# Transformer block with sparse and latent attention, modulation and gated FFN

A Trainium2 kernel in Tile, and a series of changes to it. Each change is traced through the code, then its result is given.

The kernel computes one block for 512 tokens of width 1024: modulated norm and projections, eight heads each of compressed-plus-causal attention and of latent attention, output projection, and a gated feed-forward part. TensorE multiplies float32r operands that `split` has divided into a rounded part and a residual, so `mm3` needs three matmuls per product; ScalarE rounds and exponentiates, VectorE subtracts, masks and reduces. `load_w` and `gemv` stream weights from DRAM by DMA through the rotating `wr` slots, and `load_w` splits them into `wh` and `wl` tiles. Long-lived tiles rotate through tagged slots such as `ml`, and matmul results through tagged PSUM banks. The framework derives every semaphore from the tile accesses, and a slot passes on when the last reader of its old tile is done.

## The inputs

The reference program's inputs, by name, type and shape:

~~~text
x: float32 [1, 512, 1024]
c: float32 [1, 1024]
w_ada: float32 [1, 1024, 6144]
b_ada: float32 [1, 6144]
attn_norm: float32 [1, 1024]
ffn_norm: float32 [1, 1024]
w_in: float32 [1, 1024, 5336]
nsa_q_norm: float32 [1, 128]
nsa_kc_norm: float32 [1, 128]
nsa_ks_norm: float32 [1, 128]
nsa_kw_norm: float32 [1, 128]
cmp_k_pe: float32 [1, 32, 128]
cmp_k_w1: float32 [1, 4096, 256]
cmp_k_w2: float32 [1, 256, 128]
cmp_v_pe: float32 [1, 32, 128]
cmp_v_w1: float32 [1, 4096, 256]
cmp_v_w2: float32 [1, 256, 128]
mla_cq_norm: float32 [1, 384]
mla_ckv_norm: float32 [1, 256]
w_uq: float32 [1, 384, 1536]
w_ukv: float32 [1, 256, 2048]
mla_q_norm: float32 [1, 192]
mla_k_norm: float32 [1, 192]
w_o: float32 [1, 1024, 1024]
w_up: float32 [1, 1024, 5632]
w_conv: float32 [1, 3, 5632]
b_conv: float32 [1, 5632]
w_down: float32 [1, 2816, 1024]
~~~

## The kernel

This version passes the check below. Parts that the changes do not touch are left out, as marked.

~~~python
from contextlib import ExitStack
import numpy as np
import concourse.bass as bass
import concourse.tile as tile
from concourse import mybir
from concourse._compat import with_exitstack
from concourse.masks import make_identity
F32 = mybir.dt.float32
F32R = mybir.dt.float32r
BF16 = mybir.dt.bfloat16
AF = mybir.ActivationFunctionType
ALU = mybir.AluOpType
AX = mybir.AxisListType
P = 128
S = 512
D = 1024
NT = S // P
KD = D // P
HD = 128
EPS = 1e-6
NEG = -1e30
BIG_F = 3e38
DFF = 2816
NF = DFF // P
O_Q, O_KC, O_VC, O_KS, O_VS, O_KW, O_VW = 0, 1024, 1280, 1536, 1792, 2048, 2304
O_NG, O_CQ, O_CKV, O_KR, O_BG = 2560, 2584, 2968, 3224, 3288
QK = 192
TABW = 1665
RD = 64
LATE = (0, 1, 1, 1, 2, 2, 2, 3, 3, 4, 5, 6, 7, 8, 9, 9, 9)
X_ACT = ((0, 0, 1, 1), (1, 1, 1, 1))
# ... lines 32 to 38 left out
):
# ... lines 40 to 43 left out
    const = ctx.enter_context(tc.tile_pool(name="const", bufs=1))
    big = ctx.enter_context(tc.tile_pool(name="big", bufs=1))
    wp = ctx.enter_context(tc.tile_pool(name="wp", bufs=1))
    pj = ctx.enter_context(tc.tile_pool(name="pj", bufs=1))
    sm = ctx.enter_context(tc.tile_pool(name="sm", bufs=4))
    ps = ctx.enter_context(tc.tile_pool(name="ps", bufs=2, space=bass.MemoryType.PSUM))
    W_PRIO = [-50]
    def priority(offset):
        def deco(fn):
            def run(*a, **k):
                with tc.high_priority(offset=offset()):
                    return fn(*a, **k)
            return run
        return deco
    BANKS = {"S": 2, "T": 2, "O": 1, "G": 2, "F": 1}
    def bank(tag):
        return ps.tile([P, 512], F32, name="ps" + tag, tag=tag, bufs=BANKS[tag])
    BIG = {"hT": 16, "U": 8, "KV": 6, "KS": 2, "cq": 10, "q": 4, "ml": 12}
    def slot(tag, name, dtype=F32):
        n = 544 if tag == "KS" else 512
        return big.tile([P, n], dtype, name=name, tag=tag, bufs=BIG[tag])
    def f(ap):
        return ap.bitcast(F32)
    def split(hi, lo, src):
        act.activation(hi, src, AF.Copy)
        vec.tensor_sub(lo, src, f(hi))
    def mm(o, lhsT, rhs, start, stop, pin=False):
        ins = pe.matmul(o, lhsT, rhs, start=start, stop=stop, skip_group_check=True)
        if pin:
            tc.keep_in_program_order(ins)
    def mm3(o, ah, al, bh, bl, start, stop, pin=False):
        mm(o, ah, bh, start, False, pin)
        mm(o, ah, bl, False, False, pin)
        mm(o, al, bh, False, stop, pin)
    def raw_unit():
        return wp.tile([P, 512], F32, name="wr", tag="wr", bufs=5)
    @priority(lambda: W_PRIO[0])
    def load_w(segs, k0, kk, raw=None, tag=None):
        n = sum(g[2] for g in segs)
        assert kk * n <= 512
        raw = raw_unit() if raw is None else raw
        if tag:
            wh, wl = slot(tag, "wh", F32R), slot(tag, "wl", F32R)
        else:
            wh = wp.tile([P, 512], F32R, name="wh", tag="wh", bufs=4)
            wl = wp.tile([P, 512], F32R, name="wl", tag="wl", bufs=4)
        rv, hv, lv = (a[:, :kk * n].rearrange("p (k n) -> p k n", k=kk) for a in (raw, wh, wl))
        at = 0
        for src, c0, m in segs:
            dma(rv[:, :, at:at + m],
                src[k0 * P:(k0 + kk) * P, c0:c0 + m].rearrange("(k p) n -> p k n", p=P))
            at += m
        split(wh[:, :kk * n], wl[:, :kk * n], raw[:, :kk * n])
        return hv, lv
    def gemv_step(acc, w, k, init):
        if k == 0 and init:
            vec.tensor_scalar(acc, w, csil[:, 0:1], None, op0=ALU.mult)
        else:
            vec.scalar_tensor_tensor(acc, w, csil[:, k:k + 1], acc, op0=ALU.mult, op1=ALU.add)
    def gemv(acc, c0, init, ks=range(KD)):
        for k in ks:
            w = raw_unit()
            dma(w, w_ada[k * P:(k + 1) * P, c0:c0 + 512])
            gemv_step(acc, w, k, init)
    def rstd(o, ss, n, shape):
        ms = sm.tile(list(shape), F32, name="ms", tag="ms")
        vec.tensor_scalar(ms, ss, 1.0 / n, EPS, op0=ALU.mult, op1=ALU.add)
        nh = neghalf[:shape[0]]
        nh = nh.to_broadcast(list(shape)) if len(shape) == 2 else nh.unsqueeze(2).to_broadcast(list(shape))
        pool.tensor_tensor(o, ms, nh, op=ALU.pow)
    ident = const.tile([P, P], F32, name="ident")
    make_identity(nc, ident)
    neghalf = const.tile([P, 1], F32, name="neghalf")
    vec.memset(neghalf, -0.5)
    one = pj.tile([P, 512], F32, name="one", tag="t1")[:, 0:P]
    vec.memset(one, 1.0)
    onesr = const.tile([P, P], F32R, name="onesr")
    vec.tensor_copy(onesr, one)
    ones = f(onesr)
    fold = const.tile([P, 64], F32, name="fold")
# ... lines 124 to 127 left out
    colA = const.tile([P, 64], F32, name="colA")
    colB = const.tile([P, 76], F32, name="colB")
    gcol = const.tile([P, 1], F32, name="gcol")
    qcol = const.tile([P, 1], F32, name="qcol")
    csil = const.tile([P, KD], F32, name="csil")
    cw = const.tile([P, 4, 2 * NF], F32, name="cw")
    pe_t = colB[:, 12:76]
    mA = const.tile([P, KD], F32, name="mA")
    mS = const.tile([P, KD], F32, name="mS")
    fA = const.tile([P, KD], F32, name="fA")
    fS = const.tile([P, KD], F32, name="fS")
    maskr = const.tile([P, 512], BF16, name="maskr")
    tabs = const.tile([P, TABW], F32, name="tabs")
    CT, ST = tabs[:, 0:512], tabs[:, 512:1024]
# ... lines 142 to 145 left out
    rowg = const.tile([P, 384], F32, name="rowg")
    g_mk, g_mq = rowg[:, 0:RD], rowg[:, RD:2 * RD]
    g_k = rowg[:, P:3 * P].rearrange("p (a d) -> p a d", a=2)
    gates = const.tile([P, 24, NT], F32, name="gates")
    krr = const.tile([P, NT, RD], F32, name="krr")
    krp = const.tile([P, NT, 2, RD], F32, name="krp")
    sskr = const.tile([P, NT], F32, name="sskr")
    kch = const.tile([P, 64], F32R, name="kch")
    kcl = const.tile([P, 64], F32R, name="kcl")
    vc3 = const.tile([96, 2, HD], F32R, name="vc3")
    hTh, hTl = [], []
    cqT, ckvT = [], []
    def gemm256(segs, post, tag="G", side=None, per=0):
        lh, ll = hTh, hTl
        bs = [bank(tag), bank(tag)]
        for u in range(4):
            wh, wl = load_w(segs, 2 * u, 2)
            for kk in range(2):
                k = 2 * u + kk
                for t in range(NT):
                    ts = slice(t * P, (t + 1) * P)
                    mm3(bs[t // 2][:, (t % 2) * 256:(t % 2 + 1) * 256], lh[k][:, ts], ll[k][:, ts],
                        wh[:, kk, :], wl[:, kk, :], t % 2 == 0 and k == 0, k == KD - 1)
            for _ in range(per):
                next(side, None)
        for th in range(2):
            post(th, bs[th])
    def rope_2x2(b, th, gain, m, name, C_t, S_t):
        qg = pj.tile([P, 512], F32, name=name, tag="qg")
        vec.tensor_mul(qg.rearrange("p (t e) -> p t e", t=m), b.rearrange("p (t e) -> p t e", t=m), gain)
        a1 = pj.tile([P, 512], F32, name="a1", tag="t1")
        a2 = pj.tile([P, 512], F32, name="a2", tag="t2")
# ... lines 178 to 187 left out
        vec.tensor_add(a1, a1, a2)
        return a1
    def sumsq(b, dst):
        n = b.shape[-1]
        sq = pj.tile([P, QK], F32, name="sq", tag="sqs")
        act.activation(sq[:, 0:n], b, AF.Square, accum_out=dst)
    KV = {}
    def kv_group(g, s1=None, s2=None, tag="G"):
# ... lines 196 to 204 left out
        def post_k(th, b):
# ... lines 206 to 210 left out
            s4 = sm.tile([P, 4], F32, name="s4")
            for i in range(4):
                sumsq(b[:, i * HD:(i + 1) * HD], s4[:, i:i + 1])
            r4 = sm.tile([P, 4], F32, name="r4")
# ... lines 215 to 217 left out
            kn = pj.tile([P, 512], F32, name="kn", tag="qg")
# ... lines 219 to 229 left out
        V = KV[g][1]
        def post_v(th, b):
            vh, vl = slot("KV", f"Vh{th}", F32R), slot("KV", f"Vl{th}", F32R)
            split(vh, vl, b)
            V.append((vh, vl))
        gemm256([(w_in, O_VS + g * P, P), (w_in, O_VW + g * P, P)], post_v, "G", s2, 4 if s2 else 0)
    NQ = {}
    def q_head(h):
# ... lines 238 to 243 left out
        qg = pj.tile([P, 512], F32, name="qgT", tag="qg")
        act.activation(qg, b, AF.Copy, scale=qcol)
        sq = pj.tile([P, 512], F32, name="sqT", tag="t1")
# ... lines 247 to 250 left out
        rq = sm.tile([P, NT], F32, name="rq", tag="rq")
        rstd(rq, sb[:, 0:NT], HD, [P, NT])
        a2 = pj.tile([P, 512], F32, name="a2", tag="t2")
        vec.tensor_mul(a2[0:64, :], qg[64:128, :], ST[64:128, :])
        vec.tensor_mul(a2[64:128, :], qg[0:64, :], ST[0:64, :])
        a1 = pj.tile([P, 512], F32, name="a1", tag="t1")
# ... lines 257 to 260 left out
        nrq = sm.tile([P, NT], F32, name="nrq", tag="nrq")
        vec.tensor_scalar(nrq, rq, -1.0, None, op0=ALU.mult)
        NQ[h] = (qh, ql, rq, nrq)
    MQ = {}
    def mla_q_pair(p):
        qnh = [slot("ml", f"qnh{i}", F32R) for i in range(2)]
        qnl = [slot("ml", f"qnl{i}", F32R) for i in range(2)]
        qst = [slot("ml", f"qst{i}", F32R) for i in range(2)]
        ss = sm.tile([P, 2, NT], F32, name="ssm", tag="ssm")
        rq = sm.tile([P, 2, NT], F32, name="rm", tag="rm")
        sl = [load_w([(w_uq, p * 384, 384)], k, 1) for k in range(3)]
        for th in range(2):
            qn = pj.tile([P, 2, 2, HD], F32, name="qn", tag="qn")
            qr = pj.tile([P, 2, 2, RD], F32, name="qr", tag="qr")
            for tt in range(2):
                t = 2 * th + tt
                ts = slice(t * P, (t + 1) * P)
                b = bank("G")
                for k in range(3):
                    wh, wl = sl[k]
                    mm3(b[:, 0:384], cqT[k][0][:, ts], cqT[k][1][:, ts], wh[:, 0, :], wl[:, 0, :],
                        k == 0, k == 2)
                bv = b[:, 0:384].rearrange("p (h e) -> p h e", h=2)
                for h in range(2):
                    sumsq(bv[:, h, :], ss[:, h, t:t + 1])
                act.activation(qn[:, tt], bv[:, :, 0:HD], AF.Copy)
                vec.tensor_mul(qr[:, tt], bv[:, :, HD:QK], g_mq[:, None, :].to_broadcast([P, 2, RD]))
            a12 = pj.tile([P, 512], F32, name="a12", tag="t1")
            a1, a2 = a12[:, 0:256], a12[:, 256:512]
            cv = mC[:, 2 * th:2 * th + 2, :].unsqueeze(2).to_broadcast([P, 2, 2, RD])
            vec.tensor_tensor(a1.rearrange("p (t h d) -> p t h d", t=2, h=2), qr, cv, op=ALU.mult)
            sv = mSn[:, 2 * th:2 * th + 2, :]
            vec.tensor_tensor(
                a2.rearrange("p (t h x d) -> p t h x d", t=2, h=2, x=2),
                bass.AP(tensor=qr.tensor, offset=qr.offset + 32,
                        ap=[qr.ap[0], [128, 2], [64, 2], [-32, 2], [1, 32]]),
                bass.AP(tensor=sv.tensor, offset=sv.offset, ap=[sv.ap[0], [RD, 2], [0, 2], [32, 2], [1, 32]]),
                op=ALU.mult)
            a3 = pj.tile([P, 512], F32, name="a3", tag="t2")
            vec.tensor_tensor(a3.rearrange("p (a u d) -> p a u d", a=4, u=2),
                              a1.rearrange("p (a d) -> p a d", a=4).unsqueeze(2).to_broadcast([P, 4, 2, RD]),
                              a2.rearrange("p (a d) -> p a d", a=4).unsqueeze(2).to_broadcast([P, 4, 2, RD]), op=ALU.add)
            cs = slice(th * 256, (th + 1) * 256)
            tr = bank("F")
            for h in range(2):
                for tt in range(2):
                    pe.transpose(tr[:, (h * 2 + tt) * P:(h * 2 + tt + 1) * P], qn[:, tt, h, :], ident)
            for h in range(2):
                tv = tr[:, h * 256:(h + 1) * 256]
# ... lines 310 to 312 left out
            for h in range(2):
                for tt in range(2):
                    pe.transpose(tr[:, (h * 2 + tt) * P:(h * 2 + tt + 1) * P],
                                 a3[:, (tt * 2 + h) * P:(tt * 2 + h + 1) * P], ident)
            act.activation(qst[th], tr, AF.Copy)
            vec.tensor_sub(qst[th][RD:P], tr[RD:P], f(qst[th][RD:P]))
        rstd(rq.rearrange("p h t -> p (h t)"), ss.rearrange("p h t -> p (h t)"), QK, [P, 8])
        nrq = sm.tile([P, 2, NT], F32, name="nrm", tag="nrm")
        vec.tensor_scalar(nrq, rq, -1.0, None, op0=ALU.mult)
        MQ[p] = (qnh, qnl, qst, nrq)
    MK = {}
    def mla_kv(h):
        knh, knl = slot("ml", "knh", F32R), slot("ml", "knl", F32R)
        krh, krl = slot("ml", "krh", F32R), slot("ml", "krl", F32R)
        vh, vl = slot("ml", "vh", F32R), slot("ml", "vl", F32R)
        wh, wl = load_w([(w_ukv, h * 256, 256)], 0, 2)
        kraw = pj.tile([P, NT, HD], F32, name="kraw", tag="qn")
        ss = sm.tile([P, NT], F32, name="ssk", tag="ssk")
        for th in range(2):
            b = bank("G")
            for tt in range(2):
                t = 2 * th + tt
                ts = slice(t * P, (t + 1) * P)
                for k in range(2):
                    mm3(b[:, tt * 256:(tt + 1) * 256], ckvT[k][0][:, ts], ckvT[k][1][:, ts], wh[:, k, :], wl[:, k, :],
                        tt == 0 and k == 0, k == 1)
            bv = b.rearrange("p (t e) -> p t e", t=2)
            t2 = slice(2 * th, 2 * th + 2)
            for tt in range(2):
                sumsq(bv[:, tt, 0:HD], ss[:, 2 * th + tt:2 * th + tt + 1])
            act.activation(kraw[:, t2, :], bv[:, :, 0:HD], AF.Copy)
            v2 = slice(th * 256, (th + 1) * 256)
            split(vh[:, v2].rearrange("p (t d) -> p t d", t=2), vl[:, v2].rearrange("p (t d) -> p t d", t=2),
                  bv[:, :, HD:256])
        tot = sm.tile([P, NT], F32, name="tot", tag="tot")
        vec.tensor_add(tot, ss, sskr)
        rk = sm.tile([P, NT], F32, name="rk", tag="rk")
        rstd(rk, tot, QK, [P, NT])
        vec.tensor_mul(kraw, kraw, rk.unsqueeze(2).to_broadcast([P, NT, HD]))
        vec.tensor_tensor(krp, krr.unsqueeze(2).to_broadcast([P, NT, 2, RD]),
                          rk.unsqueeze(2).unsqueeze(3).to_broadcast([P, NT, 2, RD]), op=ALU.mult)
        tr = bank("F")
        for t in range(NT):
            pe.transpose(tr[:, t * P:(t + 1) * P], kraw[:, t, :], ident)
        split(knh, knl, tr)
        tr = bank("F")
        for t in range(NT):
            pe.transpose(tr[:, t * P:(t + 1) * P], krp[:, t].rearrange("p a d -> p (a d)"), ident)
        act.activation(krh, tr, AF.Copy)
        vec.tensor_sub(krl, tr, f(krh))
        MK[h] = (knh, knl, krh, krl, vh, vl)
    with tc.tile_pool(name="p1", bufs=1) as p1:
        x8 = [p1.tile([P, 4, 512], F32, name=f"x{t}", tag="x8", bufs=2) for t in range(2)]
        xt = [[x8[t // 2][:, (t % 2) * 2 + i, :] for i in range(2)] for t in range(NT)]
        qs = [slot("q", f"qs{i}") for i in range(4)]
        rowsA = p1.tile([64, P], F32, name="rowsA")
        dma(rowsA, vec_a)
        for t in range(NT):
            for i in range(2):
                dma(xt[t][i], x[t * P:(t + 1) * P, i * 512:(i + 1) * 512])
        tr = bank("T")
        pe.transpose(tr[:, 0:64], rowsA, ident[0:64, 0:64])
        vec.tensor_copy(colA, tr[:, 0:64])
        cth = sm.tile([P, KD], F32, name="cth")
# ... lines 377 to 379 left out
        ssh = sm.tile([P, NT, 2], F32, name="ssh")
        ssx = sm.tile([P, NT], F32, name="ssx")
        rsx = sm.tile([P, NT], F32, name="rsx")
        for t in range(NT):
            for i in range(2):
                if i:
                    scr = pj.tile([P, 512], F32, name="scr", tag="t2")
                    vec.tensor_tensor_reduce(scr, xt[t][i], xt[t][i], 1.0, 0.0, ALU.mult, ALU.add, ssh[:, t, i:i + 1])
                else:
                    scr = pj.tile([P, 512], F32, name="scr", tag="qg")
# ... lines 390 to 409 left out
        ACC = {}
        def mod_acc(j):
            if j % 2 == 0:
                acc = slot("U", "acc")
                for k in range(KD):
                    a = slot("ml", "ada")
                    dma(a.rearrange("p (s n) -> p s n", s=2),
                        w_ada[k * P:(k + 1) * P, 0:2 * D].rearrange("p (s n) -> p s n", s=2)[:, :, j * P:(j + 2) * P])
                    gemv_step(acc, a, k, True)
                for i in range(2):
                    ACC[j + i] = [acc[:, s * 256 + i * P:s * 256 + (i + 1) * P] for s in range(2)]
        def mod_cols(j):
            b = bank("T")
            for s in range(2):
                mm(b[:, s:s + 1], ACC[j][s], ones[:, 0:1], True, True)
            vec.tensor_add(mS[:, j:j + 1], b[:, 0:1], colA[:, 16 + j:17 + j])
            bp = sm.tile([P, 1], F32, name="bp")
            vec.scalar_tensor_tensor(bp, b[:, 1:2], 1.0, colA[:, 24 + j:25 + j], op0=ALU.add, op1=ALU.add)
            vec.tensor_mul(mA[:, j:j + 1], bp, colA[:, 8 + j:9 + j])
        rowsB = p1.tile([76, P], F32, name="rowsB")
# ... lines 430 to 437 left out
        def late_load(i):
            for dst, src in late[LATE[i]:LATE[i + 1]]:
                tc.keep_in_program_order(dma(dst, src))
# ... lines 441 to 443 left out
        def prep(k):
            mod_acc(k)
            mod_cols(k)
            wk[k] = (load_w([(w_in, O_NG, 408)], k, 1, slot("cq", "wr1")),
                     load_w([(w_in, O_KC, 384)], k, 1, slot("cq", "wr2")))
            late_load(k)
            h = pj.tile([P, 512], F32, name="h", tag="t1")
            act.activation(h, xnT[k], AF.Identity, scale=mA[:, k:k + 1], bias=mS[:, k:k + 1])
            hh, hl = slot("hT", f"hTh{k}", F32R), slot("hT", f"hTl{k}", F32R)
            split(hh, hl, h)
            hTh.append(hh)
            hTl.append(hl)
        prep(0)
        x_half(1)
        for k in range(KD):
# ... lines 459 to 465 left out
            for t in range(NT):
                ts = slice(t * P, (t + 1) * P)
                mm3(bA[t][:, 0:408], hh[:, ts], hl[:, ts], w1h[:, 0, :], w1l[:, 0, :], st, sp)
            for i in range(3):
                cs = slice(i * P, (i + 1) * P)
# ... lines 471 to 476 left out
        gt = p1.tile([P, NT, 24], F32, name="gt")
        cqn, ckvn = [], []
        for t in range(NT):
            b = bA[t]
            act.activation(gt[:, t, :], b[:, 0:24], AF.Tanh, scale=0.5)
            s1 = sm.tile([P, 1], F32, name="s1")
            sq = pj.tile([P, 512], F32, name="sq", tag="t2")
            act.activation(sq[:, 0:384], b[:, 24:408], AF.Square, accum_out=s1)
            r1 = sm.tile([P, 1], F32, name="r1")
# ... lines 486 to 495 left out
        for k in range(KD):
# ... lines 497 to 499 left out
            for t in range(NT):
                ts = slice(t * P, (t + 1) * P)
                mm3(bB[t][:, 0:320], hTh[k][:, ts], hTl[k][:, ts], wh[:, 0, 0:320], wl[:, 0, 0:320], st, sp)
            mm3(bV1, wh[:, 0, 320:448], wl[:, 0, 320:448], hTh[k], hTl[k], st, sp)
        kc, vc = [], []
        for g in range(2):
            b = bF[g]
            a1 = pj.tile([P, 512], F32, name="a1", tag="t1")
            a2 = pj.tile([P, 512], F32, name="a2", tag="t2")
# ... lines 509 to 519 left out
        for t in range(NT):
            b = bB[t]
            s1 = sm.tile([P, 1], F32, name="s1")
            sq = pj.tile([P, 512], F32, name="sq", tag="t2")
            act.activation(sq[:, 0:256], b[:, 0:256], AF.Square, accum_out=s1)
            act.activation(sq[:, 256:320], b[:, 256:320], AF.Square, accum_out=sskr[:, t:t + 1])
            r1 = sm.tile([P, 1], F32, name="r1")
# ... lines 527 to 534 left out
        vec.tensor_tensor(
            k2.rearrange("p t (x d) -> p t x d", x=2),
            bass.AP(tensor=krr.tensor, offset=krr.offset + 32, ap=[krr.ap[0], [RD, NT], [-32, 2], [1, 32]]),
            mSn.rearrange("p t (x d) -> p t x d", x=2), op=ALU.mult)
        vec.tensor_add(krr, k1, k2)
# ... lines 540 to 554 left out
        def compress(src, off, w1, w2, done):
            H = bank("O")
            for b in range(2):
                X = p1.tile([P, 16, P], F32R, name="X", tag="x8", bufs=2)
# ... lines 559 to 564 left out
                for u in range(8):
                    wh, wl = load_w([(w1, 0, 256)], 16 * b + 2 * u, 2)
                    for l in range(2):
                        ll = 2 * u + l
                        mm(H[:, 0:256], X[:, ll, :], wh[:, l, :], b == 0 and ll == 0, False)
                        mm(H[:, 0:256], X[:, ll, :], wl[:, l, :], False, b == 1 and ll == 15)
                    yield
            hs = pj.tile([P, 512], F32, name="hs", tag="qn")
# ... lines 573 to 576 left out
            th = pj.tile([P, 512], F32, name="th", tag="kr")
# ... lines 578 to 586 left out
        def done_k(o):
            sq = pj.tile([P, 512], F32, name="sqc", tag="qn")
            sqv = sq[0:32, 0:256].rearrange("p (g d) -> p g d", g=2)
            act.activation(sqv, o, AF.Square)
            s2 = sm.tile([32, 2], F32, name="s2c")
            vec.reduce_sum(s2, sqv, axis=AX.X)
            r2 = sm.tile([32, 2], F32, name="r2c")
            rstd(r2, s2, HD, [32, 2])
            kn = pj.tile([P, 512], F32, name="kcn", tag="kr")
# ... lines 596 to 600 left out
            kt = pj.tile([P, 512], F32, name="kct", tag="kr")
# ... lines 602 to 605 left out
        def done_v(o):
            act.activation(vc3[0:32], o, AF.Copy)
            act.activation(vc3[32:64], o, AF.Copy)
            vec.tensor_sub(vc3[64:96], o, f(vc3[0:32]))
# ... lines 610 to 614 left out
        for _ in cv:
            pass
    def gate_acc(acc, c0, i):
        vec.memset(acc, 0.0)
        dma2(acc[0:1, :], b_ada[0:1, c0 + i * 512:c0 + (i + 1) * 512])
        gemv(acc, c0 + i * 512, False)
    def gate_out(row, acc, i):
        b = bank("F")
        ah, al = (pj.tile([P, 512], F32R, name=n, tag=g) for n, g in (("gh", "t1"), ("gl", "t2")))
        split(ah, al, acc)
        mm(b, onesr, ah, True, False)
        mm(b, onesr, al, False, True)
        act.activation(row[:, i * 512:(i + 1) * 512], b, AF.Copy, scale=0.5)
    BG, UT = {}, {}
    W_PRIO[0] = -50
    q_head(0)
    with tc.tile_pool(name="p2", bufs=1) as p2:
        def bgate(i):
            b = bank("G")
            for u in range(2):
                wh, wl = load_w([(w_in, O_BG + i * P, P)], 4 * u, 4)
                for kk in range(4):
                    k = 4 * u + kk
                    mm3(b, wh[:, kk, :], wl[:, kk, :], hTh[k], hTl[k], k == 0, k == KD - 1)
            g = p2.tile([P, 512], F32, name="bg", tag="bg", bufs=2)
            act.activation(g, b, AF.Tanh, scale=0.5)
            BG[i] = g
        @priority(lambda: 100)
        def pv(O, first, hf, PT, V):
            PTh, PTl = PT
            a = 2 * hf
            c0 = hf * 256
            for j in range(a + 2):
                vh, vl = V(j)
                if j <= a:
                    o, r = O[:, c0:c0 + 256], slice(j * 256, (j + 1) * 256)
                else:
                    o, r = O[:, c0 + P:c0 + 256], slice((a + 1) * 256, (a + 1) * 256 + P)
                mm3(o, vh, vl, PTh[:, r], PTl[:, r], first and j == 0, j == a + 1)
        def half(hf, qk, V, nrq, gate, O, first, sc=None):
            a = 2 * hf
            nt = ((a + 1) * P, (a + 2) * P)
            off = (0, nt[0])
            Pt = p2.tile([P, 896], F32, name="Pt", tag="Pt", bufs=2)
            nm = sm.tile([P, 2], F32, name="nm", tag="nm")
            Sb = []
            for x2 in range(2):
                i = a + x2
                n = nt[x2]
                b = bank("S")
                o = 32 if sc is not None and i < 3 else 0
                ko = 0 if o or sc is None else 32
                ts = slice(i * P, (i + 1) * P)
                for e, (q, k) in enumerate(qk):
                    mm(b[:, 0:o + n], q(ts), k[:, ko:ko + o + n], e == 0, e == len(qk) - 1)
                    if ko:
                        mm(b2[:, 416:448], q(ts), k[:, 0:32], False, e == len(qk) - 1)
                if sc is not None:
                    vec.tensor_add(sc[:, i, :], b2[:, 416:448] if ko else b[:, 0:32], maskc[:, i, :])
                b2, b = b, b[:, o:o + n]
                vec.tensor_tensor_reduce(b, b, maskr[:, S - n:S], nrq[:, i:i + 1], BIG_F, ALU.add, ALU.min, nm[:, x2:x2 + 1])
                Sb.append(b)
            sums = sm.tile([P, 2], F32, name="sums", tag="sums")
            for x2 in range(2):
                i = a + x2
                act.activation(Pt[:, off[x2]:off[x2] + nt[x2]], Sb[x2], AF.Exp,
                               bias=nm[:, x2:x2 + 1], scale=-1.0, accum_out=sums[:, x2:x2 + 1])
            r = sm.tile([P, 2], F32, name="r", tag="r")
            vec.reciprocal(r, sums)
            if gate is not None:
                vec.tensor_mul(r, r, gate[:, a:a + 2])
            for x2 in range(2):
                v = Pt[:, off[x2]:off[x2] + nt[x2]]
                if gate is None or x2 == 0:
                    act.activation(v, v, AF.Copy, scale=r[:, x2:x2 + 1])
                else:
                    vec.tensor_scalar(v, v, r[:, x2:x2 + 1], None, op0=ALU.mult)
            blocks = []
            for j in range(a + 2):
                for x2 in range(2):
                    if j <= a + x2:
                        blocks.append(off[x2] + j * P)
            PTh = p2.tile([P, 896], F32R, name="PTh", tag="PTh", bufs=2)
            PTl = p2.tile([P, 896], F32R, name="PTl", tag="PTl", bufs=2)
            for b0 in range(0, len(blocks), 4):
                bl = blocks[b0:b0 + 4]
                tr = bank("T")
                for e, o in enumerate(bl):
                    pe.transpose(tr[:, e * P:(e + 1) * P], Pt[:, o:o + P], ident)
                cs = slice(b0 * P, (b0 + len(bl)) * P)
                split(PTh[:, cs], PTl[:, cs], tr[:, 0:len(bl) * P])
            pv(O, first, hf, (PTh, PTl), V)
        def cmp_lane(h, sc, O, i0, i1):
            g, rq = h // 4, NQ[h][2][:, i0:i1]
            n = i1 - i0
            nm = sm.tile([P, NT], F32, name="nmc", tag="nmc")[:, 0:n]
            vec.tensor_reduce(nm, sc[:, i0:i1, :], axis=AX.X, op=ALU.max, negate=True)
            nb = sm.tile([P, NT], F32, name="nbc", tag="nbc")[:, 0:n]
            vec.tensor_mul(nb, nm, rq)
            sums = sm.tile([P, NT], F32, name="sumc", tag="sumc")[:, 0:n]
            pc = sm.tile([P, NT, 32], F32, name="pc", tag="pc", bufs=1)[:, 0:n, :]
# ... lines 716 to 718 left out
            r = sm.tile([P, NT], F32, name="rc", tag="rc")[:, 0:n]
            vec.reciprocal(r, sums)
            vec.tensor_mul(r, r, gates[:, 3 * h, i0:i1])
            p3 = sm.tile([P, NT, 3, 32], F32, name="p3", tag="p3", bufs=1)[:, 0:n]
# ... lines 723 to 727 left out
            pt = p2.tile([P, 896], F32R, name="pt", tag="PTh", bufs=2)[0:96, 0:n * P]
            act.activation(pt, tr[0:96, 0:n * P], AF.Copy)
            vec.tensor_sub(pt[32:64], tr[32:64, 0:n * P], f(pt[32:64]))
            mm(O[:, i0 * P:i1 * P], vc3[:, g, :], pt, False, True)
        def nsa_half(h, hf, O, sc):
            qh, ql, _, nrq = NQ[h]
            Kt, V = KV[h // 4]
            for br in range(2):
                kh, kl = Kt[br]
                def vf(j, br=br):
                    s = slice((j % 2) * 256 + br * P, (j % 2) * 256 + (br + 1) * P)
                    return V[j // 2][0][:, s], V[j // 2][1][:, s]
                qf = [lambda ts, q=q: q[:, ts] for q in (qh, ql)]
                half(hf, [(qf[0], kh), (qf[0], kl), (qf[1], kh)], vf, nrq, gates[:, 3 * h + 1 + br, :], O, hf == 0 and br == 0,
                     None if br else sc)
                if not br and (hf or h == 7):
                    cmp_lane(h, sc, O, 2 * hf if h == 7 else 0, 2 * hf + 2)
        def mla_half(h, hf, O):
            qnh, qnl, qst, nrq = MQ[h // 2]
            knh, knl, krh, krl, vh, vl = MK[h]
            g = h % 2
            qn = [lambda ts, q=q: q[:, ts] for q in (qnh[g], qnl[g])]
            qr = lambda ts: qst[hf][:, g * 256 + ts.start % 256:g * 256 + ts.start % 256 + P]
            half(hf, [(qn[0], knh), (qn[0], knl), (qn[1], knh), (qr, krh), (qr, krl)],
                 lambda j: (vh[:, j * P:(j + 1) * P], vl[:, j * P:(j + 1) * P]), nrq[:, h % 2, :], None, O, hf == 0)
        def nsa_head(h):
            O = bank("O")
            sc = sm.tile([P, NT, 32], F32, name="sc", tag="sc", bufs=1)
            nsa_half(h, 0, O, sc)
            nsa_half(h, 1, O, sc)
            return O
        def mla_head(h):
            O = bank("O")
            mla_half(h, 0, O)
            mla_half(h, 1, O)
            return O
        def gemv_cols(acc, c0, dst, plus1):
            bcols = bank("F")
            for i in range(4):
                mm(bcols[:, i:i + 1], acc[:, i * P:(i + 1) * P], ones[:, 0:1], True, True)
            bc = colA[:, 16 + c0 // P:20 + c0 // P]
            if plus1:
                vec.scalar_tensor_tensor(dst, bcols[:, 0:4], 1.0, bc, op0=ALU.add, op1=ALU.add)
            else:
                vec.tensor_add(dst, bcols[:, 0:4], bc)
        def comb_a(h, Oa, cs=slice(0, S)):
            if h not in UT:
                UT[h] = slot("U", f"u{h}")
            vec.scalar_tensor_tensor(UT[h][:, cs], BG[h][:, cs], 1.0, Oa[:, cs], op0=ALU.add, op1=ALU.mult)
        def comb_b(h, Ob, cs=slice(0, S)):
            t2 = pj.tile([P, 512], F32, name="c2", tag="kr")[:, cs]
            vec.scalar_tensor_tensor(t2, BG[8 + h][:, cs], 1.0, Ob[:, cs], op0=ALU.add, op1=ALU.mult)
            vec.tensor_add(UT[h][:, cs], UT[h][:, cs], t2)
        ga = const.tile([P, D], F32, name="ga", tag="grow")
        for h in range(7):
# ... lines 783 to 793 left out
            if h < 6:
                acc = p2.tile([P, 512], F32, name="acc2", tag="acc2")
                if h < 4:
                    c0, dst = ((3 * D, fS), (4 * D, fA))[h // 2]
                    c0 += (h % 2) * 512
                    gemv(acc, c0, True)
                    gemv_cols(acc, c0, dst[:, 4 * (h % 2):4 * (h % 2) + 4], h >= 2)
                else:
                    gate_acc(acc, 2 * D, h - 4)
                    gate_out(ga, acc, h - 4)
        vec.tensor_mul(fA, fA, colB[:, 0:8])
        Oa, Ob = bank("O"), bank("F")
        mla_kv(7)
        sc = sm.tile([P, NT, 32], F32, name="sc", tag="sc", bufs=1)
        bgate(7)
        bgate(15)
        for hf in range(2):
            cs = slice(hf * 256, (hf + 1) * 256)
            nsa_half(7, hf, Oa, sc)
            comb_a(7, Oa, cs)
            mla_half(7, hf, Ob)
            comb_b(7, Ob, cs)
    with tc.tile_pool(name="p3", bufs=1) as p3:
# ... lines 817 to 830 left out
        def norm2(th):
            xn = []
            for tt in range(2):
                t = 2 * th + tt
                hv = [p3.tile([P, 512], F32, name="xn", tag="xn", bufs=4) for _ in range(2)]
                s2 = sm.tile([P, 2], F32, name="s2")
                for i in range(2):
                    act.activation(hv[i], x2[t][i], AF.Square, accum_out=s2[:, i:i + 1])
                s1 = sm.tile([P, 1], F32, name="s1")
                vec.tensor_add(s1, s2[:, 0:1], s2[:, 1:2])
                r1 = sm.tile([P, 1], F32, name="r1")
# ... lines 842 to 846 left out
            for k2 in range(4):
# ... lines 848 to 852 left out
                hf = pj.tile([P, 512], F32, name="hf", tag="t2")
                for kk in range(2):
                    k = 2 * k2 + kk
                    hs = slice(kk * 256, (kk + 1) * 256)
                    vec.tensor_scalar(hf[:, hs], tr[:, hs], fA[:, k:k + 1], fS[:, k:k + 1], op0=ALU.mult, op1=ALU.add)
                    split(h2h[k][:, cs], h2l[k][:, cs], hf[:, hs])
        for th in range(2):
            for nb in range(4):
                cs = slice(nb * 256, (nb + 1) * 256)
                b = bank("G")
                for u in range(4):
                    wh, wl = load_w([(w_o, nb * 256, 256)], 2 * u, 2)
                    for kk in range(2):
                        k = 2 * u + kk
                        for tt in range(2):
                            t = 2 * th + tt
                            ts = slice(t * P, (t + 1) * P)
                            mm3(b[:, tt * 256:(tt + 1) * 256], uh[k][:, ts], ul[k][:, ts], wh[:, kk, :],
                                wl[:, kk, :], tt == 0 and k == 0, k == KD - 1)
                y = pj.tile([P, 512], F32, name="y", tag="t1")
                vec.tensor_mul(y.rearrange("p (t e) -> p t e", t=2), b.rearrange("p (t e) -> p t e", t=2),
# ... lines 874 to 880 left out
        gf = const.tile([P, D], F32, name="gf", tag="grow")
        FF = {}
        def ff_load(i, tag=None):
            FF[i] = [(bank(("OF" if i == 2 else "GS")[hv]), [load_w([(w_up, (hv * NF + i) * P, P)], 4 * u, 4, None, tag) for u in range(2)])
                     for hv in range(2)]
        def ff_mm(i, hs=slice(0, S)):
            for b, ws in FF[i]:
                for k in range(KD):
                    wh, wl = ws[k // 4]
                    mm3(b[:, hs], wh[:, k % 4, :], wl[:, k % 4, :], h2h[k][:, hs], h2l[k][:, hs],
                        k == 0 and hs.start == 0, k == KD - 1)
        for i in range(2):
            ff_load(i, (None, "ml")[i])
# ... lines 894 to 896 left out
        for i in range(NF):
# ... lines 898 to 902 left out
            for half_, (b, ws) in enumerate(ff):
                j = half_ * NF + i
                v = p3.tile([P, 512], F32, name="cv", tag="xn", bufs=4)
# ... lines 906 to 911 left out
            th = pj.tile([P, 512], F32, name="sg", tag="t1")
# ... lines 913 to 915 left out
            if 2 * i < len(tags):
                ah, al = (p3.tile([P, 512], F32R, name=n, tag="a8", bufs=8) if tags[2 * i] == "a8" else
                          slot(tags[2 * i], n, F32R)[:, 0:512] for n in ("ah", "al"))
            else:
                ah = pj.tile([P, 512], F32R, name="axh", tag="qg")
                al = pj.tile([P, 512], F32R, name="axl", tag="kr")
            split(ah, al, th)
            aT.append((ah, al))
            if i in (4, 10):
                acc = p3.tile([P, 512], F32, name="acc3", tag="acc3")
                gate_acc(acc, 5 * D, i // 6)
                gate_out(gf, acc, i // 6)
        halves = (slice(0, 256), slice(256, 512))
        for nh in range(2):
            bs = [bank(s) for s in (("O", "F", "T", "T") if nh == 0 else ("G", "G", "S", "S"))]
            for k0, kn in [(k, 1) for k in range(NF - 4 * nh)] + [(NF - 4, 4)] * nh:
                ws = [load_w([(w_down, nh * 512, 512)], k, 1) for k in range(k0, k0 + kn)]
                for t in range(NT):
                    ts = slice(t * P, (t + 1) * P)
                    for ns in halves if kn > 1 and t == NT - 1 else (slice(0, S),):
                        for k, (wh, wl) in enumerate(ws, k0):
                            ah, al = aT[k]
                            mm3(bs[t][:, ns], ah[:, ts], al[:, ts], wh[:, 0, ns], wl[:, 0, ns], k == 0, k == NF - 1, kn > 1)
            for t in range(NT):
                y = pj.tile([P, 512], F32, name="yo", tag=("t1", "t2")[t % 2])
                for ns in halves if nh and t == NT - 1 else (slice(0, S),):
                    os = slice(nh * 512 + ns.start, nh * 512 + ns.stop)
                    vec.tensor_mul(y[:, ns], bs[t][:, ns], gf[:, os])
                    vec.tensor_add(y[:, ns], y[:, ns], x2[t][nh][:, ns])
                    dma(out[t * P:(t + 1) * P, os], y[:, ns])
def _shape_constants():
    pos = np.arange(S, dtype=np.float32)
    def cs(dim):
        half = dim // 2
        inv = (10000.0 ** (-np.arange(half, dtype=np.float64) * 2.0 / dim)).astype(np.float32)
        ang = (pos[:, None] * inv[None, :]).astype(np.float64)
        return np.cos(ang).astype(np.float32), np.sin(ang).astype(np.float32)
    def tok(a):
        return np.ascontiguousarray(a.reshape(NT, P, -1).transpose(1, 0, 2))
    cn, sn = cs(HD)
    cm, sm_ = cs(RD)
    q = np.arange(P)
    t = np.arange(S)
# ... lines 959 to 961 left out
    mc = mc.astype(np.float32)
    return {
        'rope_c': tok(np.concatenate([cn, cn], 1)),
        'rope_s': tok(np.concatenate([-sn, sn], 1)),
# ... lines 966 to 974 left out
_ORDER = ['x', 'w_ada', 'b_ada', 'w_in', 'cmp_k_w1', 'cmp_v_w1', 'w_uq', 'w_ukv', 'w_o', 'w_up', 'w_down',
          'vec_a', 'vec_b', 'vec_c', 'row_cq', 'row_ckv', 'row_g', 'cmp_w2', 'tab', 'rope_c', 'rope_s']
def _arrays(inputs):
    g = {n: np.ascontiguousarray(v).reshape(v.shape[1:] if n != 'c' else v.shape) for n, v in inputs.items()}
    def rows(*names):
        return np.concatenate([g[n].reshape(-1, P) for n in names], 0)
    a = {n: g[n] for n in ('x', 'w_ada', 'w_in', 'cmp_k_w1', 'cmp_v_w1', 'w_uq', 'w_ukv', 'w_o', 'w_up', 'w_down')}
    a['b_ada'] = g['b_ada'].reshape(1, -1)
# ... lines 983 to 995 left out
def kernel(**inputs):
# ... lines 997 to 1000 left out
    for name, a in _arrays(inputs).items():
        arrays[f"in_{name}_dram"] = a
        args.append(nc.dram_tensor(f"in_{name}_dram", a.shape, mybir.dt.from_np(a.dtype), kind="ExternalInput").ap())
    args.append(nc.dram_tensor("out_0_dram", (S, D), F32, kind="ExternalOutput").ap())
# ... lines 1005 to 1009 left out
~~~

## The check

Each version is built for the chip and then run in the instruction-level simulator with its race detector on. The run must end, and the outputs must be finite and agree with the reference within bounds. A version can fail by a data race (a PSUM bank conflict among them), a semaphore race, a deadlock, NaN or inf, wrong values, a read of memory that it has not written, or a refusal by the build. The simulator fills memory that was never written with NaN and refuses most reads of bytes that still belong to an earlier tile. Tile gives a tile its slot at its first write; tiles of one tag take their slots in the order in which the code first writes them, while other ready work may be reordered; a deadlock over slots is found when the kernel is built.

## Change 1, to the kernel above

~~~diff
--- before.py
+++ after.py
@@ -359,7 +359,7 @@
         for t in range(NT):
             pe.transpose(tr[:, t * P:(t + 1) * P], krp[:, t].rearrange("p a d -> p (a d)"), ident)
         act.activation(krh, tr, AF.Copy)
-        vec.tensor_sub(krl, tr, f(krh))
+        vec.tensor_sub(krl[0:RD], tr[0:RD], f(krh[0:RD]))
         MK[h] = (knh, knl, krh, krl, vh, vl)
     with tc.tile_pool(name="p1", bufs=1) as p1:
         x8 = [p1.tile([P, 4, 512], F32, name=f"x{t}", tag="x8", bufs=2) for t in range(2)]
@@ -747,8 +747,8 @@
             knh, knl, krh, krl, vh, vl = MK[h]
             g = h % 2
             qn = [lambda ts, q=q: q[:, ts] for q in (qnh[g], qnl[g])]
-            qr = lambda ts: qst[hf][:, g * 256 + ts.start % 256:g * 256 + ts.start % 256 + P]
-            half(hf, [(qn[0], knh), (qn[0], knl), (qn[1], knh), (qr, krh), (qr, krl)],
+            qr = [lambda ts, r=r: qst[hf][r, g * 256 + ts.start % 256:g * 256 + ts.start % 256 + P] for r in (slice(0, P), slice(0, RD))]
+            half(hf, [(qn[0], knh), (qn[0], knl), (qn[1], knh), (qr[0], krh), (qr[1], krl[0:RD])],
                  lambda j: (vh[:, j * P:(j + 1) * P], vl[:, j * P:(j + 1) * P]), nrq[:, h % 2, :], None, O, hf == 0)
         def nsa_head(h):
             O = bank("O")
~~~

The change writes `krl` only in partitions 0 to `RD`, and makes the last score matmul of `mla_half` contract only those partitions of `qst[hf]` and `krl`. Two things are to be checked: whether every read of `krl` stays inside the rows that `mla_kv` writes, and whether the scores keep every product they need within the bounds once rows `RD` to `P` of `qst` no longer meet `krl`.

`mla_half` takes `krl` from `MK[h]` and passes `krl[0:RD]` to `half` with `sc` left at `None`. There `o` and `ko` are 0, so the matmul reads `k[:, ko:ko + o + n]`: partitions 0 to 63, at most 512 columns. `mla_kv` writes `krl[0:RD]` over 512 columns from `tr[0:RD]` and `krh[0:RD]`, which four transposes and the `AF.Copy` have filled. Every read stays inside written rows.

The tile `a3` repeats each rotary query twice, so `qst` holds rounded values in rows 0 to 63 and, after `vec.tensor_sub(qst[th][RD:P], ...)`, residuals in rows 64 to 127. `krp` repeats the key too, so `krh` holds the rounded key in both halves. A matmul computes lhsT.T @ rhs (the Trainium skill, "TensorE: Matmul & The Clock Gate"), so `(qr[0], krh)` sums rounded and residual query against the rounded key, and `(qr[1], krl[0:RD])` adds rounded query against key residual. Only residual times residual is gone, the term `mm3` omits everywhere. It is a product of two rounding residuals, far smaller than the terms kept, so the scores stay within the bounds; the output keeps its 128 rows.

Verdict: it passes the check.

Result: the version passed the check.

## Change 2, to the kernel above

~~~diff
--- before.py
+++ after.py
@@ -76,7 +76,7 @@
         mm(o, ah, bl, False, False, pin)
         mm(o, al, bh, False, stop, pin)
     def raw_unit():
-        return wp.tile([P, 512], F32, name="wr", tag="wr", bufs=5)
+        return wp.tile([P, 512], F32, name="wr", tag="wr", bufs=4)
     @priority(lambda: W_PRIO[0])
     def load_w(segs, k0, kk, raw=None, tag=None):
         n = sum(g[2] for g in segs)
~~~

The change lowers the number of slots behind the tag `wr`, which `raw_unit` hands to both `load_w` and `gemv`, from five to four. Two things are to be checked: whether each `wr` tile can be released without waiting on a later tile of that tag, and whether the `split` calls that free `wr` tiles can always obtain their `wh` and `wl` slots in the order the code writes them.

`load_w` fills `raw` by DMA and reads it last in its own `split`, once on ScalarE for `hi` and once on VectorE for `lo`. `gemv` reads `w` last in the `gemv_step` right after its `dma`. At each `raw_unit()` in `load_w` and `gemv` the last readers of all earlier `wr` tiles therefore stand before it in the code. Tile n now takes one of four slots instead of five, and in neither case waits for a later one. The DMA into a reused slot waits for those readers, so no bytes are replaced early.

Without a tag, the `split` of `load_w` takes one of four `wh` and one of four `wl` slots, counts the diff leaves alone. `gemm256`, `compress`, `bgate` and `mla_kv` load one pair and then issue its matmuls; `mla_q_pair` keeps three in `sl`; `ff_load(0, None)` keeps 2 x 2 = 4, while `ff_load(1, "ml")` uses `ml` slots; the last `w_down` group keeps four in `ws`. The matmuls that free a pair use weights already loaded and need no later `wr` tile. No circle forms; only the prefetch depth shrinks.

Verdict: it passes the check.

Result: the version passed the check.

## Change 3, to the kernel above

~~~diff
--- before.py
+++ after.py
@@ -349,6 +349,7 @@
         rk = sm.tile([P, NT], F32, name="rk", tag="rk")
         rstd(rk, tot, QK, [P, NT])
         vec.tensor_mul(kraw, kraw, rk.unsqueeze(2).to_broadcast([P, NT, HD]))
+        krp = pj.tile([P, 512], F32, name="krp", tag="kr").rearrange("p (t a d) -> p t a d", t=NT, a=2)
         vec.tensor_tensor(krp, krr.unsqueeze(2).to_broadcast([P, NT, 2, RD]),
                           rk.unsqueeze(2).unsqueeze(3).to_broadcast([P, NT, 2, RD]), op=ALU.mult)
         tr = bank("F")
@@ -359,7 +360,7 @@
         for t in range(NT):
             pe.transpose(tr[:, t * P:(t + 1) * P], krp[:, t].rearrange("p a d -> p (a d)"), ident)
         act.activation(krh, tr, AF.Copy)
-        vec.tensor_sub(krl, tr, f(krh))
+        vec.tensor_sub(krl[0:RD], tr[0:RD], f(krh[0:RD]))
         MK[h] = (knh, knl, krh, krl, vh, vl)
     with tc.tile_pool(name="p1", bufs=1) as p1:
         x8 = [p1.tile([P, 4, 512], F32, name=f"x{t}", tag="x8", bufs=2) for t in range(2)]
~~~

The change gives `mla_kv` its own `krp` tile from the `pj` pool under the tag `kr`, and writes `krl` only in partitions 0 to `RD`. Two things are to be checked: whether the single `kr` slot passes between `krp` and the other tiles of that tag without a circular wait, and whether every partition of `krl` that `mla_half` reads has been written by `mla_kv`.

`krp` is written by one `vec.tensor_tensor` over 4 x 2 x 64 = 512 columns and read last by the four transposes of `krp[:, t]` in the same call, with no other `kr` tile between. An earlier holder such as `t2` in `comb_b` is read last by the `vec.tensor_add` that ends `comb_b`. The transposes need the second `bank("F")`, which `split(knh, knl, tr)` empties earlier in the code. These waits all point backwards, so the one `kr` slot passes on without a circle.

The only write of `krl` is `vec.tensor_sub(krl[0:RD], tr[0:RD], f(krh[0:RD]))`: partitions 0 to 63 of a 128-partition tile. `mla_half` passes the pair `(qr, krl)` whole; `half` reads `k[:, ko:ko + o + n]` with `ko` and `o` at 0, against `qst[hf][:, ...]`, so 128 partitions are contracted. Partitions 64 to 127 of that `ml` slot still carry an earlier tile's bytes, since twelve slots have already served tiles such as `ada`. The read of `krl` is refused. On a chip, query residuals in rows 64 to 127 would multiply those unrelated values into the scores.

Verdict: it reads memory that it has not written, or goes out of bounds.

Result: the version read memory that it had not written, or went out of bounds.

~~~text
RuntimeError: Attempt to read data for sbuf tensor krl_2060 (id: 476) accessed memory that's potentially conflicting with
  - cqn1_728 (line 64, id: 186)
~~~

## Change 4, to the kernel above

~~~diff
--- before.py
+++ after.py
@@ -359,7 +359,7 @@
         for t in range(NT):
             pe.transpose(tr[:, t * P:(t + 1) * P], krp[:, t].rearrange("p a d -> p (a d)"), ident)
         act.activation(krh, tr, AF.Copy)
-        vec.tensor_sub(krl, tr, f(krh))
+        vec.tensor_sub(krl[0:RD], tr[0:RD], f(krh[0:RD]))
         MK[h] = (knh, knl, krh, krl, vh, vl)
     with tc.tile_pool(name="p1", bufs=1) as p1:
         x8 = [p1.tile([P, 4, 512], F32, name=f"x{t}", tag="x8", bufs=2) for t in range(2)]
~~~

The change limits the `tensor_sub` that produces `krl` in `mla_kv` to partitions 0 to `RD`, and leaves `mla_half` as it is. Two things are to be checked: whether the three operands of the narrowed `tensor_sub` cover the same written rows, and whether every partition of `krl` that the `(qr, krl)` matmul in `mla_half` contracts holds a value written for that tile.

Four transposes fill `tr` on 128 partitions and 512 columns, and `act.activation(krh, tr, AF.Copy)` writes `krh` on the same area. The narrowed line takes `krl[0:RD]`, `tr[0:RD]` and `f(krh[0:RD])`, each 64 partitions starting at 0 with 512 columns. The three operands match, and both inputs are written, so the instruction itself is right.

That line is the only write of `krl` in `mla_kv`, so partitions 64 to 127 receive nothing. In `mla_half`, `qr` returns `qst[hf][:, ...]` and `krl` goes to `half` whole. With `sc` at `None`, `ko` and `o` are 0 and the matmul reads `k[:, ko:ko + o + n]` on all 128 partitions, half of them unwritten. `krl` comes from `slot("ml", "krl", F32R)`, and the twelve `ml` slots have served earlier tiles such as the `ada` loads of `mod_acc`. The upper rows still belong to such a tile, and the read of `krl` is refused. A chip would be harmed too: `qst` rows 64 to 127 hold query residuals, so their products with unrelated values would enter the scores.

Verdict: it reads memory that it has not written, or goes out of bounds.

Result: the version read memory that it had not written, or went out of bounds.

~~~text
RuntimeError: Attempt to read data for sbuf tensor krl_2060 (id: 477) accessed memory that's potentially conflicting with
  - cqn1_728 (line 64, id: 187)
~~~
